# A change to a kernel

A Trainium2 kernel in Tile for eight cores. Each change is traced through the code before it is run; then its result is given, and at the end why.

## The inputs

From the reference program:

~~~python
D_MODEL = 1024
BATCH = 1
SEQ = 1024
DEPTH = 1
N_MIXERS = 2
N_META = 16
FOX_HEADS = 16
FOX_HEAD_DIM = D_MODEL // FOX_HEADS
FOX_Q_BLOCK = 128
HGRN_EXPAND = 128
HGRN_HEADS = D_MODEL // HGRN_EXPAND
HGRN_DK = HGRN_EXPAND
HGRN_DV = D_MODEL // HGRN_HEADS
HGRN_CHUNK = 64
FFN_HIDDEN = -(-8 * D_MODEL // (3 * 256)) * 256
N_FOX = (DEPTH + N_MIXERS - 1) // N_MIXERS
N_HGRN = DEPTH // N_MIXERS
EPS = 1e-6
kernel_name = "fox_hgrn2_interleaved_meta_trunk"
_drawn_inputs = setup_float32
def setup_float32(seed: int = 0) -> dict:
    key = jax.random.key(0)
    ks = jax.random.split(key, 18)
    D = D_MODEL
    nrm = lambda k, shape, fan: jax.random.normal(k, shape, jnp.float32) * fan ** -0.5
    gain = lambda k, shape: 1.0 + 0.02 * jax.random.normal(k, shape, jnp.float32)
    return {
        "x": jax.random.normal(ks[0], (BATCH, SEQ, D), jnp.float32),
        "meta_tokens": jax.random.normal(ks[1], (N_META, D), jnp.float32),
        "attn_norm": gain(ks[2], (DEPTH, D)),
        "ffn_norm": gain(ks[3], (DEPTH, D)),
        "final_norm": gain(ks[4], (D,)),
        "fox_w_in": nrm(ks[5], (N_FOX, D, 4 * D + FOX_HEADS), D),
        "fox_b_f": jax.random.uniform(ks[6], (N_FOX, FOX_HEADS), jnp.float32, 1.0, 4.0),
        "fox_q_norm": gain(ks[7], (N_FOX, FOX_HEAD_DIM)),
        "fox_k_norm": gain(ks[8], (N_FOX, FOX_HEAD_DIM)),
        "fox_w_out": nrm(ks[9], (N_FOX, D, D), D),
        "hgrn_w_in": nrm(ks[10], (N_HGRN, D, 4 * D), D),
        "hgrn_lower_bounds": 0.1 * jax.random.normal(ks[11], (DEPTH, D), jnp.float32),
        "hgrn_g_norm": gain(ks[12], (N_HGRN, HGRN_DV)),
        "hgrn_w_out": nrm(ks[13], (N_HGRN, D, D), D),
        "ffn_w_in": nrm(ks[14], (DEPTH, D, 2 * FFN_HIDDEN), D),
        "ffn_w_out": nrm(ks[15], (DEPTH, FFN_HIDDEN, D), FFN_HIDDEN),
    }
def setup_float32(seed=0):
    import zlib
    import numpy as np
    out = dict(_drawn_inputs(seed))
    spreads = {}
    factors = {'meta_tokens': 3.561,
     'attn_norm': 8.0,
     'ffn_norm': 4.117,
     'final_norm': 2.873,
     'fox_q_norm': 8.0,
     'fox_k_norm': 8.0}
    for name, (base, spread) in spreads.items():
        noise = np.random.default_rng([zlib.crc32(name.encode()), seed]).standard_normal(out[name].shape)
        drawn = base * np.exp(spread * noise) if base else spread * noise
        out[name] = __import__('jax').numpy.asarray(drawn.astype(out[name].dtype))
    for name, factor in factors.items():
        out[name] = (out[name] * factor).astype(out[name].dtype)
    return out
def setup_inputs():
    return {k: jnp.asarray(v).astype(jnp.bfloat16) for k, v in setup_float32(0).items()}
~~~

## The kernel

This version passes the check below.

~~~python
import concourse.bass as bass
import concourse.tile as tile
from concourse import mybir
from concourse.kernels.custom_comms.operand import DstId, remote_transfer
from concourse.libnrt import PhysicalAddress, get_dma_mask_from_physical, logical_to_physical_core_id
BF, F16, F32 = mybir.dt.bfloat16, mybir.dt.float16, mybir.dt.float32
ACT = mybir.ActivationFunctionType
ALU = mybir.AluOpType
AX = mybir.AxisListType
D = 1024
KT = 8
NT = 8
HID = 2816
HB = 22
EPS = 1e-6
NA = 69
CS = 16.0
ORDER = """
Z0 Z1 Z2 S2 R2 S1 G W1a Z3 Z4 W1b W1c S0 W1d Z5 R1 Z6 R0 Q1 F1 Z7 S4 Q2 S3 N1 W2a W2b W2c Z8 W2d F2 R4 Q4 F4 R3 N2 Q3 Q0
S8 S6 V3 N4 F0 F3 V1 R8 R6 S5 L0 S7 N0 Q6 N3 F6 R5 Q5 R7 C0 q00 N6 F5 V4 N5 Q8 M K00 Q7 F7 K01 F8 N8 q01 L1 N7 V2 a_0 V5
b_0 a_1 a_2 a_3 b_1 b_2 b_3 q11 g0 C1 b_4 e_0 a_4 q10 b_5 K10 V7 a_5 c_0 c_1 K11 c_2 c_3 a_6 e_1 c_4 V6 c_5 b_6 c_6 A_0
A_1 c_7 c_8 B_0 V8 c_9 e_2 A_2 g1 e_3 A_3 e_4 c_10 B_1 d_0 B_2 e_5 A_4 C_0 A_5 B_3 C_1 A_6 e_6 B_4 d_1 C_2 E_0 d_2 d_3
C_3 E_1 d_4 B_5 C_4 B_6 C_5 C_6 C_7 E_2 d_5 d_6 E_3 C_8 C_9 D_0 D_1 E_4 E_5 C_10 D_2 D_3 E_6 D_4 D_5 E_7 O0 D_6 O1
"""
ENGINES = """
S0=DVE S1=DVE V1=ACT S2=DVE V2=ACT S3=ACT V3=DVE S4=DVE V4=ACT S5=DVE V5=ACT S6=ACT V6=ACT S7=ACT V7=ACT S8=DVE V8=ACT
w1_0=ACT w1_1=ACT w1_2=DVE w1_3=DVE w1_4=ACT w1_5=DVE w1_6=POOL w1_7=ACT w2_0=ACT w2_1=DVE w2_2=DVE w2_3=DVE w2_4=DVE
w2_5=ACT w2_6=ACT w2_7=ACT K00=DVE q00=ACT K01=ACT q01=ACT K10=ACT q10=ACT K11=ACT q11=ACT ma=ACT mb=DVE mc=DVE md=DVE
me=DVE O0=ACT O1=DVE V0=DVE
"""
def input_shard_spec():
    return {}
def kernel(tc, ins, outs):
    nc = tc.nc
    x = ins["x"][0]
    meta = ins["meta_tokens"]
    w_in = ins["fox_w_in"][0]
    out = outs[0][0]
    cpool = tc.sbuf_pool(name="const", bufs=1)
    work = tc.sbuf_pool(name="work", bufs=2)
    pp = tc.psum_pool(name="psum", bufs=1)
    with cpool as cp, work as wk, pp as ps:
        def bank(dt=F32, tag="bk", bufs=6):
            return ps.tile([128, 512 if dt == F32 else 1024], dt, name=tag, tag=tag, bufs=bufs)
        hT = [cp.tile([128, KT, 512], BF, name="w8", tag="w8", bufs=16) for _ in range(2)]
        hTm = cp.tile([128, KT, 16], BF, name="hTm")
        g12 = cp.tile([8, 128], BF, name="g12")
        nc.gpsimd.dma_start(out=g12[:], in_=ins["attn_norm"][0].rearrange("(kt p) -> kt p", p=128))
        nc.sync.dma_start_transpose(out=hT[0][:, :, 0:256], in_=x[0:256, :])
        pid_w = nc.scalar.partition_id()
        wraw = cp.tile([128, KT, 516], BF, name="wraw", tag="wraw_act")
        w_src = w_in[:, 0:4 * D].rearrange("(kt p) (s c) -> p kt s c", p=128, s=4)
        def load_w(s, c0):
            nc.scalar.dma_start(out=wraw[:, :, c0:c0 + 128], in_=w_src[:, :, s, bass.ds(pid_w * 128, 128)])
        load_w(0, 0)
        load_w(1, 130)
        nc.sync.dma_start_transpose(out=hTm[:], in_=meta[:, :])
        nc.scalar.dma_start(
            out=wraw[:, :, 128:130],
            in_=w_in[:, bass.ds(pid_w * 2 + 4 * D, 2)].rearrange("(kt p) n -> p kt n", p=128))
        nc.sync.dma_start_transpose(out=hT[0][:, :, 256:512], in_=x[256:512, :])
        load_w(2, 258)
        nc.sync.dma_start_transpose(out=hT[1][:], in_=x[512:1024, :])
        nc.scalar.preload_act_table_set("natural_log_exp_and_others")
        load_w(3, 386)
        pid = nc.sync.partition_id()
        bfb = cp.tile([128, 2], BF, name="bfb")
        nc.sync.dma_start(out=bfb[:], in_=ins["fox_b_f"][0:1, bass.ds(pid * 2, 2)].broadcast_to([128, 2]))
        gqk = cp.tile([64, 2], BF, name="gqk")
        nc.sync.dma_start(out=gqk[:, 0:1], in_=ins["fox_q_norm"][0].rearrange("(p o) -> p o", o=1))
        nc.sync.dma_start(out=gqk[:, 1:2], in_=ins["fox_k_norm"][0].rearrange("(p o) -> p o", o=1))
        wfi_src = ins["ffn_w_in"][0].rearrange("(kt p) n -> p kt n", p=128)
        wfo_src = ins["ffn_w_out"][0].rearrange("(b p) n -> p b n", p=128)
        wo_src = ins["fox_w_out"][0].rearrange("(kt p) n -> p kt n", p=128)
        wfi, wfo, wo = {}, [], []
        def load_wfi(b):
            if b < 20:
                for a, o in enumerate((0, HID)):
                    t = cp.tile([128, KT, 512], BF, name="w8", tag="w8", bufs=16)
                    nc.sync.dma_start(out=t[:], in_=wfi_src[:, :, o + b * 128:o + b * 128 + 512])
                    for j in range(4):
                        wfi[a, b + j] = (t, j * 128)
                return
            t = cp.tile([128, KT, 512], BF, name="w8", tag="w8", bufs=16)
            for a, o in enumerate((0, HID)):
                nc.sync.dma_start(out=t[:, :, a * 256:(a + 1) * 256], in_=wfi_src[:, :, o + 20 * 128:o + 22 * 128])
                for j in range(2):
                    wfi[a, 20 + j] = (t, a * 256 + j * 128)
        def load_rows(src, lst, b, e):
            t = cp.tile([128, 4, D], BF, name="w8", tag="w8", bufs=16)
            nc.sync.dma_start(out=t[:, 0:e - b, :], in_=src[:, b:e, :])
            lst.extend((t, j) for j in range(e - b))
        load_wfi(0)
        load_rows(wo_src, wo, 0, 4)
        load_rows(wo_src, wo, 4, 8)
        xown = cp.tile([128, D], BF, name="xown")
        nc.sync.dma_start(out=xown[:], in_=x[bass.ds(pid * 128, 128), :])
        gffn = cp.tile([128, D], BF, name="gffn")
        nc.sync.dma_start(out=gffn[:], in_=ins["ffn_norm"][0:1, :].broadcast_to([128, D]))
        for b in range(4, HB, 4):
            load_wfi(b)
        gfin = cp.tile([128, D], BF, name="gfin")
        nc.sync.dma_start(out=gfin[:], in_=ins["final_norm"].rearrange("(o n) -> o n", o=1).broadcast_to([128, D]))
        for b in range(0, HB, 4):
            load_rows(wfo_src, wfo, b, min(HB, b + 4))
        zz = cp.tile([128, 256], BF, name="zz")
        nc.vector.memset(zz[:], 0.0)
        ones_f = cp.tile([128, 128], F32, name="ones_f")
        nc.gpsimd.memset(ones_f[:], 1.0)
        ones_b = cp.tile([128, 1], BF, name="ones_b")
        nc.gpsimd.memset(ones_b[:], 1.0)
        ident = cp.tile([128, 128], F16, name="ident")
        identb = cp.tile([128, 128], BF, name="identb")
        for t in (identb, ident):
            nc.gpsimd.affine_select(out=t[:], in_=ones_f[:], pattern=[[-1, 128]], compare_op=ALU.is_equal,
                                    fill=0.0, base=0, channel_multiplier=1)
        neg_f = cp.tile([128, 128], F32, name="neg_f")
        nc.gpsimd.memset(neg_f[:], -1.0 / CS)
        upper = cp.tile([128, 128], F32, name="upper")
        nc.gpsimd.affine_select(out=upper[:], in_=neg_f[:], pattern=[[1, 128]], compare_op=ALU.is_ge,
                                fill=0.0, base=0, channel_multiplier=-1)
        zero_f = cp.tile([128, 128], F32, name="zero_f")
        nc.gpsimd.memset(zero_f[:], 0.0)
        mqk = cp.tile([128, 128], BF, name="mqk")
        nc.gpsimd.affine_select(out=mqk[:], in_=zero_f[:], pattern=[[-1, 128]], compare_op=ALU.is_ge,
                                fill=-1e30, base=0, channel_multiplier=1)
        mkq = cp.tile([128, 128], BF, name="mkq")
        nc.gpsimd.affine_select(out=mkq[:], in_=zero_f[:], pattern=[[1, 128]], compare_op=ALU.is_ge,
                                fill=-1e30, base=0, channel_multiplier=-1)
        expo = cp.tile([128, 4], F32, name="expo")
        nc.gpsimd.memset(expo[:], -0.5)
        g1 = cp.tile([128, KT], F32, name="g1")
        fbuf = cp.tile([128, 2, 9], F32, name="fbuf")
        nc.vector.memset(fbuf[:, :, 0], 1e4)
        logf = cp.tile([128, 2, 9], F32, name="logf")
        pre = cp.tile([128, 2, 10], F32, name="pre")
        nc.vector.memset(pre[:, :, 0], 0.0)
        cneg = cp.tile([128, 2, 9], F32, name="cneg")
        vaug = cp.tile([128, 9, 130], BF, name="vaug")
        nc.vector.memset(vaug[:, :, 64:65], 1.0)
        qk = cp.tile([128, 9, 4, 72], F16, name="qk")
        nc.gpsimd.memset(qk[:, :, 0:2, 64:66], 0.0)
        nc.gpsimd.memset(qk[:, :, 0:2, 66:69], CS)
        nc.gpsimd.memset(qk[:, :, 2:4, 64:66], CS)
        kgain = cp.tile([128, 1], F32, name="kgain")
        nc.gpsimd.memset(kgain[:], 1.0)
        wg = cp.tile([128, KT, 514], F16, name="wg", tag="wg_hy")
        def gains(dst):
            pt = bank(BF)
            nc.tensor.transpose(pt[:, 0:8], g12[:], identb[0:8, 0:8])
            nc.vector.tensor_copy(dst[:], pt[:, 0:8])
        on = dict(t.split("=") for t in ENGINES.split())
        def scaled(which, out, in_, scale):
            if on[which] == "ACT":
                nc.scalar.activation(out=out, in_=in_, func=ACT.Copy, scale=scale)
            else:
                eng = nc.vector if on[which] == "DVE" else nc.gpsimd
                eng.tensor_scalar(out=out, in0=in_, scalar1=scale, scalar2=None, op0=ALU.mult)
        def copied(which, out, in_):
            if on[which] == "ACT":
                nc.scalar.copy(out, in_)
            else:
                nc.vector.tensor_copy(out, in_)
        def scale_w(w, z):
            c0, c1 = ((0, 258), (258, 514))[w - 1]
            for kt in (2 * z, 2 * z + 1):
                scaled(f"w{w}_{kt}", wg[:, kt, c0:c1], wraw[:, kt, c0:c1], g1[:, kt:kt + 1])
        qT = [cp.tile([128, 1024], F16, name=f"qT{h}", tag=f"qT{h}") for h in range(2)]
        kT = [cp.tile([128, 1024], F16, name=f"kT{h}", tag=f"kT{h}") for h in range(2)]
        kTm = cp.tile([128, 2, 16], F16, name="kTm")
        for t in (kTm, kT[0], qT[0], kT[1], qT[1]):
            nc.vector.memset(t[64:128], 0.0)
        sig = cp.tile([128, 8, 128], F32, name="sig")
        obuf = cp.tile([128, 8, 128], BF, name="obuf")
        oT = cp.tile([128, 1024], BF, name="oT")
        st_ = {}
        def busy(n, src=None):
            src = zz if src is None else src
            b = bank()
            for _ in range(n):
                nc.tensor.matmul(b[:, 0:256], lhsT=zz[:, 0:128], rhs=src[:, 0:256], start=True, stop=True)
        def rows(i):
            return 16 if i == 0 else 128
        def xT(i, kt, n=1):
            if i == 0:
                return hTm[:, kt, :] if n == 1 else hTm[:, kt:kt + n, :]
            t0 = (i - 1) % 4 * 128
            h = hT[(i - 1) // 4]
            return h[:, kt, t0:t0 + 128] if n == 1 else h[:, kt:kt + n, t0:t0 + 128]
        def a_square(i):
            sx = wk.tile([128, KT, 128], BF, name="sx", tag="sx", bufs=4)
            o, a = sx[:, :, 0:rows(i)], xT(i, 0, KT)
            if on[f"S{i}"] == "ACT":
                nc.scalar.activation(out=o, in_=a, func=ACT.Square)
            else:
                eng = nc.vector if on[f"S{i}"] == "DVE" else nc.gpsimd
                eng.tensor_tensor(out=o, in0=a, in1=a, op=ALU.mult)
            st_["x", i] = sx
        def a_stat(i):
            p, sx = rows(i), st_["x", i]
            b = bank()
            for kt in range(KT):
                nc.tensor.matmul(b[0:p, 0:1], lhsT=sx[:, kt, 0:p], rhs=ones_b[:], start=(kt == 0), stop=(kt == KT - 1))
            r = wk.tile([128, 4], F32, name="r", tag="r", bufs=9)
            nc.vector.tensor_scalar(out=r[0:p, 3:4], in0=b[0:p, 0:1], scalar1=1.0 / D, scalar2=EPS, op0=ALU.mult, op1=ALU.add)
            nc.gpsimd.tensor_tensor(out=r[0:p, 0:1], in0=r[0:p, 3:4], in1=expo[0:p, 0:1], op=ALU.pow)
            nc.gpsimd.tensor_scalar(out=r[0:p, 1:2], in0=r[0:p, 3:4], scalar1=EPS, scalar2=None, op0=ALU.mult)
            if i:
                nc.gpsimd.tensor_scalar(out=r[0:p, 2:3], in0=r[0:p, 0:1], scalar1=-1.0, scalar2=None, op0=ALU.mult)
            st_["r", i] = r
        def values(i, v):
            p, r = rows(i), st_["r", i]
            scaled(f"V{i}" if i else "V0", vaug[0:p, i, :].rearrange("p (h d) -> p h d", d=65)[:, :, 0:64],
                   v.rearrange("p (h d) -> p h d", d=64), r[0:p, 0:1])
        def a_projqk(i):
            p, r = rows(i), st_["r", i]
            c0, nh = (0, 4) if i else (128, 2)
            pj = bank()
            for kt in range(KT):
                nc.tensor.matmul(pj[0:p, 0:258], lhsT=xT(i, kt), rhs=wg[:, kt, c0:c0 + 258], start=(kt == 0), stop=(kt == KT - 1))
            if i:
                pj4 = pj[0:p, 0:260].rearrange("p (s c) -> p s c", c=130)[:, :, 0:128].rearrange("p s (a d) -> p s a d", d=64)
                f = pj[0:p, 128:130]
            else:
                pj4 = pj[0:p, 2:130].rearrange("p (s a d) -> p s a d", s=1, d=64)
                f = pj[0:p, 0:2]
            sq = wk.tile([128, 4, 64], F32, name="sq", tag="sq", bufs=2)
            nc.scalar.activation(out=sq[0:p, 0:nh].rearrange("p (s a) d -> p s a d", a=2), in_=pj4, func=ACT.Square)
            if i == 0:
                values(0, pj[0:p, 130:258])
            s4 = wk.tile([128, 4], F32, name="s4", tag="s4", bufs=9)
            nc.vector.reduce_sum(s4[0:p, 0:nh], sq[0:p, 0:nh], axis=AX.X)
            r4 = wk.tile([128, 4], F32, name="r4", tag="r4", bufs=9)
            tmp = wk.tile([128, 4], F32, name="rs_tmp", tag="rs_tmp", bufs=9)
            nc.gpsimd.tensor_scalar(out=tmp[0:p, 0:nh], in0=s4[0:p, 0:nh], scalar1=1.0 / 64, scalar2=r[0:p, 1:2], op0=ALU.mult, op1=ALU.add)
            nc.gpsimd.tensor_tensor(out=r4[0:p, 0:nh], in0=tmp[0:p, 0:nh], in1=expo[0:p, 0:nh], op=ALU.pow)
            st_["p", i] = (pj4, r4, f)
        def a_forget(i):
            p, r, f = rows(i), st_["r", i], st_["p", i][2]
            nc.vector.scalar_tensor_tensor(out=fbuf[0:p, :, i], in0=f, scalar=r[0:p, 0:1], in1=bfb[0:p, :], op0=ALU.mult, op1=ALU.add)
        def a_projv(i):
            pj = bank()
            for kt in range(KT):
                nc.tensor.matmul(pj[:, 0:256], lhsT=xT(i, kt), rhs=wg[:, kt, 258:514], start=(kt == 0), stop=(kt == KT - 1))
            values(i, pj[:, 0:128])
            nc.scalar.activation(out=sig[:, i - 1, :], in_=pj[:, 128:256], func=ACT.Exp, scale=st_["r", i][:, 2:3])
        def a_norm(i):
            p, nh = rows(i), 4 if i else 2
            pj4, r4, _ = st_["p", i]
            nc.vector.tensor_tensor(out=qk[0:p, i, 4 - nh:4, 0:64].rearrange("p (s a) d -> p s a d", a=2), in0=pj4,
                                    in1=r4[0:p, 0:nh].rearrange("p (s a) -> p s a", a=2).unsqueeze(3).broadcast_to([p, nh // 2, 2, 64]), op=ALU.mult)
        def a_logf(lo, i):
            n = i + 1 - lo
            z = fbuf[:, :, lo:i + 1]
            la = wk.tile([128, 2, 5], F32, name="la", tag="la", bufs=2)
            nc.scalar.activation(out=la[:, :, 0:n], in_=z, func=ACT.Abs)
            nc.scalar.activation(out=la[:, :, 0:n], in_=la[:, :, 0:n], func=ACT.Exp, scale=-1.0)
            nc.scalar.activation(out=la[:, :, 0:n], in_=la[:, :, 0:n], func=ACT.Ln, bias=1.0)
            nc.vector.scalar_tensor_tensor(out=logf[:, :, lo:i + 1], in0=z, scalar=0.0, in1=la[:, :, 0:n], op0=ALU.min, op1=ALU.subtract)
            for h in range(2):
                nc.vector.tensor_tensor_scan(out=pre[:, h, lo + 1:i + 2], data0=ones_f[:, 0:n], data1=logf[:, h, lo:i + 1],
                                             initial=pre[:, h, lo:lo + 1], op0=ALU.mult, op1=ALU.add)
        def a_cumsum(lo, i):
            pc = bank()
            pcv = pc[:, 0:18].rearrange("p (h a) -> p h a", h=2)[:, :, lo:i + 1]
            nc.tensor.matmul(pcv, lhsT=upper[:], rhs=logf[:, :, lo:i + 1], start=True, stop=False)
            nc.tensor.matmul(pcv, lhsT=neg_f[:], rhs=pre[:, :, lo:i + 1], start=False, stop=True)
            kc = [qk[:, lo:i + 1, 2:4, 66 + lv].rearrange("p a h -> p h a") for lv in range(3)]
            cn = cneg[:, :, lo:i + 1]
            nc.vector.tensor_copy(kc[0], pcv)
            nc.vector.tensor_tensor(out=kc[1], in0=pcv, in1=kc[0], op=ALU.subtract)
            nc.vector.tensor_tensor(out=cn, in0=pcv, in1=kc[0], op=ALU.subtract)
            nc.vector.tensor_tensor(out=kc[2], in0=cn, in1=kc[1], op=ALU.subtract)
        def a_kTm():
            nc.vector.scalar_tensor_tensor(out=kgain[0:64, :], in0=gqk[:, 0:1], scalar=0.125, in1=gqk[:, 1:2], op0=ALU.mult, op1=ALU.mult)
            pt = bank(F16)
            for h in range(2):
                nc.tensor.transpose(pt[0:NA, h * 16:(h + 1) * 16], qk[0:16, 0, 2 + h, 0:NA], ident[0:16, 0:16])
            nc.vector.tensor_scalar(out=kTm[0:NA].rearrange("p h t -> p (h t)"), in0=pt[0:NA, 0:32], scalar1=kgain[0:NA, :], scalar2=None, op0=ALU.mult)
        def a_qT(g, h):
            pt = bank(F16)
            for j in range(4):
                nc.tensor.transpose(pt[0:NA, j * 128:(j + 1) * 128], qk[:, 1 + 4 * g + j, h, 0:NA], ident[:])
            copied(f"q{g}{h}", qT[h][0:NA, g * 512:g * 512 + 512], pt[0:NA, 0:512])
        def a_kT(g, h):
            pt = bank(F16)
            for j in range(4):
                nc.tensor.transpose(pt[0:NA, j * 128:(j + 1) * 128], qk[:, 1 + 4 * g + j, 2 + h, 0:NA], ident[:])
            scaled(f"K{g}{h}", kT[h][0:NA, g * 512:g * 512 + 512], pt[0:NA, 0:512], kgain[0:NA, :])
        def gate(g):
            s = sig[:, 4 * g:4 * g + 4, :]
            nc.scalar.activation(out=s, in_=s, func=ACT.Ln, bias=1.0)
            nc.scalar.activation(out=s, in_=s, func=ACT.Exp, scale=-1.0)
        def p1(u, h, t0, nt):
            mx = wk.tile([128, 4, 3], F32, name="mx", tag="mx", bufs=5)
            pm = bank()
            for j in range(nt):
                i = t0 + j
                nc.tensor.matmul(pm[:, j * 16:(j + 1) * 16], lhsT=qT[h][:, i * 128:(i + 1) * 128], rhs=kTm[:, h, :], start=True, stop=True)
            nc.vector.reduce_max(mx[:, 0:nt, 0], pm[:, 0:nt * 16].rearrange("p (j k) -> p j k", k=16), axis=AX.X)
            yield
            for j in range(nt):
                i = t0 + j
                n = (i + 1) * 128
                lq = qT[h][:, i * 128:(i + 1) * 128]
                for a in range(0, n, 512):
                    e = min(n, a + 512)
                    b = bank()
                    nc.tensor.matmul(b[:, 0:e - a], lhsT=lq, rhs=kT[h][:, a:e], start=True, stop=e != n)
                    if e == n:
                        nc.tensor.matmul(b[:, e - a - 128:e - a], lhsT=identb[:], rhs=mqk[:], start=False, stop=True)
                    nc.vector.reduce_max(mx[:, j, 1 + a // 512:2 + a // 512], b[:, 0:e - a], axis=AX.X)
                    yield
            m = wk.tile([128, 4], F32, name="m", tag="m", bufs=5)
            nc.vector.reduce_max(m[:, 0:nt], mx[:, 0:nt, 0:2 + t0 // 4], axis=AX.X)
            nm = wk.tile([128, 4, 2], F16, name="nm", tag="nm", bufs=5)
            nc.vector.tensor_scalar(out=nm[:, 0:nt, 0], in0=m[:, 0:nt], scalar1=-1.0 / CS, scalar2=None, op0=ALU.mult)
            nc.vector.scalar_tensor_tensor(out=nm[:, 0:nt, 1], in0=m[:, 0:nt], scalar=-1.0 / CS, in1=nm[:, 0:nt, 0], op0=ALU.mult, op1=ALU.subtract)
            yield
            pt = bank(F16)
            for j in range(nt):
                nc.tensor.transpose(pt[64:66, j * 128:(j + 1) * 128], nm[:, j, :], ident[:])
            copied("m" + u, qT[h][64:66, t0 * 128:(t0 + nt) * 128], pt[64:66, 0:nt * 128])
            yield
        def p2(h, t0, nt):
            v0, W = 64 * h, nt * 128
            po = bank(F32, "po", 2)
            pov = po[:].rearrange("p (i n) -> p i n", n=128)
            qc = qT[h][:, t0 * 128:t0 * 128 + W]
            n_left = [nt + t0 * nt + nt * (nt + 1) // 2]
            def pv(parts):
                for (j, w, q0, off) in parts:
                    kp = w.shape[0]
                    for i4 in range(q0 // 128, nt):
                        n_left[0] -= 1
                        nc.tensor.matmul(pov[:, i4, 0:65], lhsT=w[:, off + i4 * 128 - q0:off + i4 * 128 - q0 + 128],
                                         rhs=vaug[0:kp, j, v0:v0 + 65], start=(j == 0 and i4 == 0), stop=(n_left[0] == 0))
            b = bank()
            nc.tensor.matmul(b[0:16, 0:W], lhsT=kTm[:, h, :], rhs=qc, start=True, stop=True)
            pTm = wk.tile([16, 512], BF, name="pTm", tag="pTm", bufs=5)
            nc.scalar.activation(out=pTm[:, 0:W], in_=b[0:16, 0:W], func=ACT.Exp)
            todo = [[(0, pTm, 0, 0)]]
            yield
            per = 512 // W
            groups = [tuple(range(j, j + per)) for j in range(0, t0, per)]
            groups += [(t0,), (t0 + 1, t0 + 3), (t0 + 2,)] if nt == 4 else [(t0, t0 + 1)]
            for grp in groups:
                b = bank()
                off, parts = 0, []
                pT = wk.tile([128, 512], BF, name="pT", tag="pT", bufs=9)
                for j in grp:
                    q0 = max(0, 128 * (j - t0))
                    n = W - q0
                    diag_ = j >= t0
                    nc.tensor.matmul(b[:, off:off + n], lhsT=kT[h][:, j * 128:(j + 1) * 128], rhs=qc[:, q0:W], start=True, stop=not diag_)
                    if diag_:
                        nc.tensor.matmul(b[:, off:off + 128], lhsT=identb[:], rhs=mkq[:], start=False, stop=True)
                    parts.append((j + 1, pT, q0, off))
                    off += n
                nc.scalar.activation(out=pT[:, 0:off], in_=b[:, 0:off], func=ACT.Exp)
                todo.append(parts)
                if len(todo) > 2:
                    pv(todo.pop(0))
                yield
            for t in todo:
                pv(t)
                yield
            assert n_left[0] == 0
            dcol, d0 = (64, 0) if h == 0 else (0, 1)
            rd = wk.tile([128, 4], F32, name="rd", tag="rd", bufs=5)
            nc.vector.reciprocal(rd[:, 0:nt], pov[:, 0:nt, dcol])
            for i4 in range(nt):
                i = t0 + i4
                nc.vector.scalar_tensor_tensor(out=obuf[:, i, 64 * h:64 * h + 64], in0=pov[:, i4, d0:d0 + 64], scalar=rd[:, i4:i4 + 1],
                                               in1=sig[:, i, 64 * h:64 * h + 64], op0=ALU.mult, op1=ALU.mult)
            yield
        def o_transpose(c):
            pt = bank(BF)
            for i4 in range(4):
                nc.tensor.transpose(pt[:, i4 * 128:(i4 + 1) * 128], obuf[:, 4 * c + i4, :], identb[:])
            copied(f"O{c}", oT[:, c * 512:(c + 1) * 512], pt[:, 0:512])
        units = dict(a=(0, 0, 4), b=(1, 0, 4), c=(0, 4, 4), d=(1, 4, 2), e=(1, 6, 2))
        gens = {u: p1(u, *v) for u, v in units.items()}
        gens.update((u.upper(), p2(*v)) for u, v in units.items())
        spans = ((0, 4), (5, 8))
        steps = dict(G=lambda: gains(g1), M=a_kTm)
        for i in range(9):
            steps.update({f"S{i}": lambda i=i: a_square(i), f"R{i}": lambda i=i: a_stat(i), f"Q{i}": lambda i=i: a_projqk(i),
                          f"N{i}": lambda i=i: a_norm(i), f"F{i}": lambda i=i: a_forget(i), f"V{i}": lambda i=i: a_projv(i)})
        for w in (1, 2):
            for z in range(4):
                steps[f"W{w}{'abcd'[z]}"] = lambda w=w, z=z: scale_w(w, z)
        for g in range(2):
            steps.update({f"L{g}": lambda g=g: a_logf(*spans[g]), f"C{g}": lambda g=g: a_cumsum(*spans[g]),
                          f"g{g}": lambda g=g: gate(g), f"O{g}": lambda g=g: o_transpose(g)})
            for h in range(2):
                steps.update({f"K{g}{h}": lambda g=g, h=h: a_kT(g, h), f"q{g}{h}": lambda g=g, h=h: a_qT(g, h)})
        with tc.manual_schedule(engines={mybir.EngineType.PE, mybir.EngineType.DVE, mybir.EngineType.Activation, mybir.EngineType.Pool}):
            for name in ORDER.split():
                if name[0] == "Z":
                    busy(3)
                elif name[1:2] == "_":
                    next(gens[name[0]])
                else:
                    steps[name]()
            orow = cp.tile([128, 8, 128], BF, name="orow")
            with tc.collective(replica_groups=[list(range(8))], shared_outs=[orow[:]], sems=1) as cc:
                (recv,) = cc.sems
                inc = cc.remote_dma_broadcast_einops(orow[:], oT[:].rearrange("p (s t) -> p s t", s=8), remote_sem=recv, rearrange="R p S t -> S p R t")
                cc.wait_inc(recv, inc, acquire=[orow[:]])
        hy = cp.tile([128, 2, 2, 512], F32, name="hy", tag="wg_hy")
        h1, y = hy[:, 0], hy[:, 1]
        hg = cp.tile([128, 2, 512], BF, name="hg", tag="qT0")
        hfT = cp.tile([128, KT, 128], F16, name="hfT", tag="qT1")
        ss2 = cp.tile([128, 4], F32, name="ss2")
        rr = cp.tile([128, 4], F32, name="rr")
        def square(src, k):
            jk = wk.tile([128, 512], BF, name="jk2", tag="jk2", bufs=1)
            nc.scalar.activation(out=jk[:, 0:src.shape[1]], in_=src, func=ACT.Square, accum_out=ss2[:, k:k + 1])
        def fold(k, init):
            nc.vector.tensor_scalar(out=rr[:, k:k + 1], in0=ss2[:, k:k + 1], scalar1=1.0 / D, scalar2=init, op0=ALU.mult, op1=ALU.add)
        def root(k):
            nc.scalar.activation(out=rr[:, k:k + 1], in_=rr[:, k:k + 1], func=ACT.Sqrt)
            nc.vector.reciprocal(rr[:, k:k + 1], rr[:, k:k + 1])
        with tc.manual_schedule(engines={mybir.EngineType.PE, mybir.EngineType.DVE, mybir.EngineType.Activation}):
            busy(16)
            for a in range(2):
                b = bank()
                for kt in range(KT):
                    nc.tensor.matmul(b[:], lhsT=orow[:, kt, :], rhs=wo[kt][0][:, wo[kt][1], a * 512:(a + 1) * 512], start=(kt == 0), stop=(kt == KT - 1))
                nc.vector.tensor_tensor(out=h1[:, a, :], in0=b[:], in1=xown[:, a * 512:(a + 1) * 512], op=ALU.add)
                square(h1[:, a, :], a)
                if a == 0:
                    nc.scalar.preload_act_table(ACT.Sqrt)
                    fold(0, EPS)
                nc.vector.tensor_tensor(out=hg[:, a, :], in0=h1[:, a, :], in1=gffn[:, a * 512:(a + 1) * 512], op=ALU.mult)
            busy(20)
            fold(1, rr[:, 0:1])
            root(1)
            diag = wk.tile([128, 128], F16, name="diag", tag="diag", bufs=1)
            nc.vector.tensor_scalar(out=diag[:], in0=ident[:], scalar1=rr[:, 1:2], scalar2=None, op0=ALU.mult)
            for a in range(2):
                b = bank()
                for j in range(4):
                    nc.tensor.matmul(b[:, j * 128:(j + 1) * 128], lhsT=hg[:, a, j * 128:(j + 1) * 128], rhs=diag[:], start=True, stop=True)
                bv = b[:].rearrange("p (k t) -> p k t", t=128)
                if a:
                    nc.scalar.copy(hfT[:, 4:8, :], bv)
                else:
                    nc.vector.tensor_copy(hfT[:, 0:4, :], bv)
            busy(4)
            act = cp.tile([128, HB, 128], BF, name="act", tag="wraw_act")
            for b0 in range(0, HB, 4):
                n = min(4, HB - b0)
                b = (bank(), bank())
                for j in range(n):
                    for a, o in enumerate((0, HID)):
                        wt, w0 = wfi[a, b0 + j]
                        for kt in range(KT):
                            nc.tensor.matmul(b[a][:, j * 128:(j + 1) * 128], lhsT=wt[:, kt, w0:w0 + 128], rhs=hfT[:, kt, :], start=(kt == 0), stop=(kt == KT - 1))
                sg = wk.tile([128, 512], F32, name="sg", tag="sx", bufs=4)
                nc.scalar.activation(out=sg[:, 0:n * 128], in_=b[0][:, 0:n * 128], func=ACT.Silu)
                nc.vector.tensor_tensor(out=act[:, b0:b0 + n, :], in0=b[1][:, 0:n * 128].rearrange("p (j t) -> p j t", t=128),
                                        in1=sg[:, 0:n * 128].rearrange("p (j t) -> p j t", t=128), op=ALU.mult)
            nc.scalar.preload_act_table(ACT.Sqrt)
            yv, hv = y.rearrange("p a n -> p (a n)"), h1.rearrange("p a n -> p (a n)")
            yo = cp.tile([128, 1024], BF, name="yo", tag="kT0")
            cols = ((0, 512), (512, 896), (896, 1024))
            for k, (n0, n1) in enumerate(cols):
                b = bank()
                for k_ in range(HB):
                    nc.tensor.matmul(b[:, 0:n1 - n0], lhsT=act[:, k_, :], rhs=wfo[k_][0][:, wfo[k_][1], n0:n1], start=(k_ == 0), stop=(k_ == HB - 1))
                nc.vector.tensor_tensor(out=yv[:, n0:n1], in0=b[:, 0:n1 - n0], in1=hv[:, n0:n1], op=ALU.add)
                square(yv[:, n0:n1], k)
                nc.vector.tensor_tensor(out=hv[:, n0:n1], in0=yv[:, n0:n1], in1=gfin[:, n0:n1], op=ALU.mult)
                fold(k, rr[:, k - 1:k] if k else EPS)
            root(2)
            for q in (2, 3):
                nc.vector.tensor_scalar(out=yo[:, q * 256:q * 256 + 256], in0=hv[:, q * 256:q * 256 + 256], scalar1=rr[:, 2:3], scalar2=None, op0=ALU.mult)
                q -= 2
                nc.scalar.activation(out=yo[:, q * 256:q * 256 + 256], in_=hv[:, q * 256:q * 256 + 256], func=ACT.Copy, scale=rr[:, 2:3])
        every = [cp.tile([128, 8, 512], BF, name="w8", tag="w8", bufs=16) for _ in range(2)]
        part = [every[q // 2][:, :, (q % 2) * 256:(q % 2) * 256 + 256] for q in range(4)]
        order = (2, 0, 3, 1)
        with tc.collective(replica_groups=[list(range(8))], shared_outs=[e[:] for e in every], sems=4) as cc:
            for arm in tc.SwitchCoreId([mybir.EngineType.Pool], n=256):
                rank = arm.logical % 8
                phys = [logical_to_physical_core_id(arm.logical - rank + r, arm.node_id_4, trn_type="TRN2") for r in range(8)]
                pa = PhysicalAddress.from_phys(phys[0], node_id=arm.node_id_4)
                mask = [get_dma_mask_from_physical(p, phys[0]) for p in phys]
                for q in order:
                    cc.remote_dma_fused([remote_transfer(
                        dst_ids=[DstId(rid=pa.rid, pnc=pa.pnc)], dma_engine_mask=mask[rank], remote_sem=cc.sems[q].sem,
                        src=yo[:, q * 256:q * 256 + 256], dst=part[q][:, rank, :])])
                if rank == 0:
                    for q in order:
                        cc.wait_inc(cc.sems[q], sum(m.bit_count() for m in mask), acquire=[part[q]])
        with tc.If(pid == 0):
            for q in order:
                nc.sync.dma_start(out=out.rearrange("(r p) f -> p r f", p=128)[:, :, q * 256:q * 256 + 256], in_=part[q])
~~~

## The check

Each version is built for the chip and then run in the instruction-level simulator with its race detector on. The run must end, and the outputs must be finite and agree with the reference within bounds. A version can fail by a data race, a semaphore race, a deadlock, NaN or inf, wrong values, a read of memory that it has not written, or a refusal by the build. The simulator fills memory that was never written with NaN and refuses most reads of bytes that still belong to an earlier tile. Tile gives a tile its slot at its first write; tiles of one tag take their slots in the order in which the code first writes them, while other ready work may be reordered; a deadlock over slots is found when the kernel is built.

## Change 1, to the kernel above

~~~diff
--- before.py
+++ after.py
@@ -16,11 +16,12 @@
 NA = 69
 CS = 16.0
 ORDER = """
-Z0 Z1 Z2 S2 R2 S1 G W1a Z3 Z4 W1b W1c S0 W1d Z5 R1 Z6 R0 Q1 F1 Z7 S4 Q2 S3 N1 W2a W2b W2c Z8 W2d F2 R4 Q4 F4 R3 N2 Q3 Q0
-S8 S6 V3 N4 F0 F3 V1 R8 R6 S5 L0 S7 N0 Q6 N3 F6 R5 Q5 R7 C0 q00 N6 F5 V4 N5 Q8 M K00 Q7 F7 K01 F8 N8 q01 L1 N7 V2 a_0 V5
-b_0 a_1 a_2 a_3 b_1 b_2 b_3 q11 g0 C1 b_4 e_0 a_4 q10 b_5 K10 V7 a_5 c_0 c_1 K11 c_2 c_3 a_6 e_1 c_4 V6 c_5 b_6 c_6 A_0
-A_1 c_7 c_8 B_0 V8 c_9 e_2 A_2 g1 e_3 A_3 e_4 c_10 B_1 d_0 B_2 e_5 A_4 C_0 A_5 B_3 C_1 A_6 e_6 B_4 d_1 C_2 E_0 d_2 d_3
-C_3 E_1 d_4 B_5 C_4 B_6 C_5 C_6 C_7 E_2 d_5 d_6 E_3 C_8 C_9 D_0 D_1 E_4 E_5 C_10 D_2 D_3 E_6 D_4 D_5 E_7 O0 D_6 O1
+Z0 Z1 Z2 S2 R2 S1 G W1a Z3 Z4 W1b W1c S0 W1d Z5 R1 Z6 R0 Q1 F1 Z7 S4 Q2 S3 P N1 W2a W2b W2c Z8 W2d F2 R4 Q4 F4 R3 N2 Q3
+Q0 P S8 S6 V3 N4 F0 F3 V1 R8 R6 S5 L0 P S7 N0 Q6 N3 F6 R5 Q5 R7 C0 q00 P N6 F5 V4 N5 Q8 M K00 Q7 P F7 K01 F8 N8 q01 L1
+N7 V2 a_0 V5 b_0 a_1 P a_2 a_3 b_1 b_2 b_3 q11 g0 C1 b_4 e_0 a_4 q10 P b_5 K10 V7 a_5 c_0 c_1 K11 c_2 c_3 a_6 e_1 c_4 V6
+P c_5 b_6 c_6 A_0 A_1 c_7 c_8 B_0 V8 P c_9 e_2 A_2 g1 e_3 A_3 e_4 c_10 B_1 d_0 B_2 P e_5 A_4 C_0 A_5 B_3 C_1 A_6 e_6 B_4
+d_1 C_2 E_0 d_2 d_3 C_3 P E_1 d_4 B_5 C_4 B_6 C_5 C_6 C_7 E_2 d_5 d_6 E_3 P C_8 C_9 D_0 D_1 E_4 E_5 C_10 D_2 D_3 E_6 D_4
+D_5 E_7 O0 D_6 O1
 """
 ENGINES = """
 S0=DVE S1=DVE V1=ACT S2=DVE V2=ACT S3=ACT V3=DVE S4=DVE V4=ACT S5=DVE V5=ACT S6=ACT V6=ACT S7=ACT V7=ACT S8=DVE V8=ACT
@@ -58,14 +59,14 @@
         nc.scalar.dma_start(
             out=wraw[:, :, 128:130],
             in_=w_in[:, bass.ds(pid_w * 2 + 4 * D, 2)].rearrange("(kt p) n -> p kt n", p=128))
+        bfb = cp.tile([128, 2], BF, name="bfb")
+        nc.scalar.dma_start(out=bfb[:], in_=ins["fox_b_f"][0:1, bass.ds(pid_w * 2, 2)].broadcast_to([128, 2]))
         nc.sync.dma_start_transpose(out=hT[0][:, :, 256:512], in_=x[256:512, :])
         load_w(2, 258)
         nc.sync.dma_start_transpose(out=hT[1][:], in_=x[512:1024, :])
         nc.scalar.preload_act_table_set("natural_log_exp_and_others")
         load_w(3, 386)
         pid = nc.sync.partition_id()
-        bfb = cp.tile([128, 2], BF, name="bfb")
-        nc.sync.dma_start(out=bfb[:], in_=ins["fox_b_f"][0:1, bass.ds(pid * 2, 2)].broadcast_to([128, 2]))
         gqk = cp.tile([64, 2], BF, name="gqk")
         nc.sync.dma_start(out=gqk[:, 0:1], in_=ins["fox_q_norm"][0].rearrange("(p o) -> p o", o=1))
         nc.sync.dma_start(out=gqk[:, 1:2], in_=ins["fox_k_norm"][0].rearrange("(p o) -> p o", o=1))
@@ -73,36 +74,37 @@
         wfo_src = ins["ffn_w_out"][0].rearrange("(b p) n -> p b n", p=128)
         wo_src = ins["fox_w_out"][0].rearrange("(kt p) n -> p kt n", p=128)
         wfi, wfo, wo = {}, [], []
-        def load_wfi(b):
+        prefetch = []
+        def block(shape=(128, KT, 512)):
+            t = cp.tile(list(shape), BF, name="w8", tag="w8", bufs=16)
+            nc.vector.memset(t[:, 0, 0:1], 0.0)
+            return t
+        def load_wfi(a, b):
+            t = block()
             if b < 20:
-                for a, o in enumerate((0, HID)):
-                    t = cp.tile([128, KT, 512], BF, name="w8", tag="w8", bufs=16)
-                    nc.sync.dma_start(out=t[:], in_=wfi_src[:, :, o + b * 128:o + b * 128 + 512])
-                    for j in range(4):
-                        wfi[a, b + j] = (t, j * 128)
+                nc.sync.dma_start(out=t[:], in_=wfi_src[:, :, a * HID + b * 128:a * HID + b * 128 + 512])
+                for j in range(4):
+                    wfi[a, b + j] = (t, j * 128)
                 return
-            t = cp.tile([128, KT, 512], BF, name="w8", tag="w8", bufs=16)
             for a, o in enumerate((0, HID)):
                 nc.sync.dma_start(out=t[:, :, a * 256:(a + 1) * 256], in_=wfi_src[:, :, o + 20 * 128:o + 22 * 128])
                 for j in range(2):
                     wfi[a, 20 + j] = (t, a * 256 + j * 128)
         def load_rows(src, lst, b, e):
-            t = cp.tile([128, 4, D], BF, name="w8", tag="w8", bufs=16)
+            t = block((128, 4, D))
             nc.sync.dma_start(out=t[:, 0:e - b, :], in_=src[:, b:e, :])
             lst.extend((t, j) for j in range(e - b))
-        load_wfi(0)
-        load_rows(wo_src, wo, 0, 4)
-        load_rows(wo_src, wo, 4, 8)
         xown = cp.tile([128, D], BF, name="xown")
+        gffn = cp.tile([128, D], BF, name="gffn")
+        gfin = cp.tile([128, D], BF, name="gfin")
         nc.sync.dma_start(out=xown[:], in_=x[bass.ds(pid * 128, 128), :])
-        gffn = cp.tile([128, D], BF, name="gffn")
         nc.sync.dma_start(out=gffn[:], in_=ins["ffn_norm"][0:1, :].broadcast_to([128, D]))
+        nc.sync.dma_start(out=gfin[:], in_=ins["final_norm"].rearrange("(o n) -> o n", o=1).broadcast_to([128, D]))
+        prefetch += [lambda: load_wfi(0, 0), lambda: load_wfi(1, 0), lambda: load_rows(wo_src, wo, 0, 4), lambda: load_rows(wo_src, wo, 4, 8)]
         for b in range(4, HB, 4):
-            load_wfi(b)
-        gfin = cp.tile([128, D], BF, name="gfin")
-        nc.sync.dma_start(out=gfin[:], in_=ins["final_norm"].rearrange("(o n) -> o n", o=1).broadcast_to([128, D]))
+            prefetch += [lambda a=a, b=b: load_wfi(a, b) for a in range(2 if b < 20 else 1)]
         for b in range(0, HB, 4):
-            load_rows(wfo_src, wfo, b, min(HB, b + 4))
+            prefetch.append(lambda b=b: load_rows(wfo_src, wfo, b, min(HB, b + 4)))
         zz = cp.tile([128, 256], BF, name="zz")
         nc.vector.memset(zz[:], 0.0)
         ones_f = cp.tile([128, 128], F32, name="ones_f")
@@ -397,7 +399,9 @@
                 steps.update({f"K{g}{h}": lambda g=g, h=h: a_kT(g, h), f"q{g}{h}": lambda g=g, h=h: a_qT(g, h)})
         with tc.manual_schedule(engines={mybir.EngineType.PE, mybir.EngineType.DVE, mybir.EngineType.Activation, mybir.EngineType.Pool}):
             for name in ORDER.split():
-                if name[0] == "Z":
+                if name == "P":
+                    prefetch.pop(0)()
+                elif name[0] == "Z":
                     busy(3)
                 elif name[1:2] == "_":
                     next(gens[name[0]])
@@ -430,6 +434,9 @@
                     nc.tensor.matmul(b[:], lhsT=orow[:, kt, :], rhs=wo[kt][0][:, wo[kt][1], a * 512:(a + 1) * 512], start=(kt == 0), stop=(kt == KT - 1))
                 nc.vector.tensor_tensor(out=h1[:, a, :], in0=b[:], in1=xown[:, a * 512:(a + 1) * 512], op=ALU.add)
                 square(h1[:, a, :], a)
+                if a == 0:
+                    while prefetch:
+                        prefetch.pop(0)()
                 if a == 0:
                     nc.scalar.preload_act_table(ACT.Sqrt)
                     fold(0, EPS)
~~~

### Trace

**1. The diff, hunk by hunk.**
- ORDER gains steps named `P`; every other step name stays in the same sequence.
- `bfb` moves from the sync queue to the scalar queue, indexed by `pid_w` in place of `pid`.
- `load_wfi` now takes `(a, b)`; a new `block()` allocates a `w8` tile (bufs=16) and writes one column of it with `nc.vector.memset(t[:, 0, 0:1], 0.0)`. `load_rows` uses it too.
- `xown`, `gffn` and `gfin` are loaded together, ahead of all weights.
- The loads become closures in the list `prefetch`.
- The schedule loop runs `prefetch.pop(0)()` for each `P`.
- In the second manual schedule, after `square(h1[:, a, :], a)` at `a == 0`, `while prefetch` drains the rest.

**2. `bfb`.** The source is `ins["fox_b_f"][0:1, bass.ds(pid_w * 2, 2)]`. `pid_w = nc.scalar.partition_id()` is set before that line and is the scalar engine's own value, already used by `load_w`. The shape stays [128, 2]. `a_forget` reads `bfb` later under the same name, and Tile derives the wait from that access. Closed.

**3. `xown`, `gffn`, `gfin`.** Each is a separate const tile with its own tag, and each is written once by a sync DMA with the old source. `pid` is assigned above them. Their first readers are in the second schedule, or later for `gfin`. The move changes only queue order. Closed.

**4. Is the memset legal, and does the DMA race with it?** The target is one BF column in SBUF at the start of the row, which is legal for VectorE. For a (128, 8, 512) tile it is element (0, 0); for (128, 4, 1024) it is also (0, 0). Both shapes occupy 8192 bytes per partition, so the slot size is unchanged. The DMA that follows overwrites the same bytes, and Tile tracks that write-after-write, so the DMA waits for the memset. The last row block has `e - b` = 2 and writes `t[:, 0:2, :]`; readers use only j = 0 and 1. The b = 20 gate/up block writes columns 0:256 and 256:512, covering the tile. No unwritten byte is read.

**5. How many blocks are there?** The list begins with 4 entries: `wfi(0,0)`, `wfi(1,0)`, `wo` rows 0-3, `wo` rows 4-7. The loop over b = 4, 8, 12, 16 adds two each, giving 8 more, and b = 20 adds one: 13. The `wfo` loop over b = 0, 4, 8, 12, 16, 20 adds 6: 19. The two `hT` tiles share the tag, so 21 tiles pass through 16 slots before `every` is allocated.

**6. How many are popped in the first schedule?** The `P` steps come after S3, Q0, L0, q00, Q7, a_1, q10, V6, V8, B_2, C_3 and E_3: 12. With `hT[0]` and `hT[1]`, that makes 14 of 16 slots. None of these 12 memsets needs a release. Block 1 takes the third slot, block 6 the eighth, block 12 the fourteenth. `wo` (blocks 3 and 4) is filled well before the output projection, so the Python lists `wo` and `wfi` are populated for their readers so far. No stall occurs here.

**7. The drain at `a == 0`.** Seven blocks remain, 13 to 19: `wfi(0,20)` as block 13, then the six `wfo` blocks.
- Blocks 13 and 14 take the two slots never used.
- Blocks 15 and 16 can take the slots of `hT[0]` and `hT[1]`, whose last readers (`Q8`, `V8` and earlier projections) lie in the first schedule.
- Blocks 17 and 18 need two more releases. Is one available? The `wo` tiles are read again by the `a = 1` matmuls, which stand later in the code. Those are PE instructions that need `orow`, `wo` and a bank; with 6 `bk` banks they do not need a later DVE result. PE can run them while DVE waits, so the two `wo` slots can be released. This pair closes.

**8. Block 19.** All other slots now hold the 11 `wfi` tiles (blocks 1, 2, 5 to 13) and the five `wfo` blocks 14 to 18: 11 + 5 = 16, full. Which tile could be released for it? Each `wfi` tile is read by `lhsT=wt[:, kt, w0:w0 + 128], rhs=hfT[:, kt, :]` in the FFN loop. `hfT[:, 0:4, :]` is written by `nc.vector.tensor_copy`, and the matmuls before that use `diag`, written by `nc.vector.tensor_scalar`, and `hg[:, 0, :]`, also written by DVE. The `wfo` tiles are read later still, after `act`, which DVE also writes.

**9. Can DVE reach those instructions first?** The memset of block 19 is a DVE instruction written before `fold(0, EPS)`, the `a = 1` add, `diag` and the `hfT` copy. The block is `tc.manual_schedule(engines={PE, DVE, Activation})`, which names DVE, so its stream follows the written order. The memset is also the tile's first write, where the slot is taken. So the memset waits for a `wfi` release, the release waits for FFN matmuls, those wait for `hfT`, and `hfT` waits for DVE instructions behind the memset. That is a cycle.

**10. Did the old code have the same cycle?** There the first write of the nineteenth block was `nc.sync.dma_start`. The sync engine is not among the manual engines, and only its queue waited for the release of `wfi(0,0)`; DVE carried on. The number of tiles is the same 21. The difference is the engine and place of the first write.

**11. Does the placement of `P` matter?** The drain empties the list at `a == 0` whatever the number of `P` steps, so all 19 first writes precede the FFN on DVE. The count in step 6 could be off without touching the cycle.

**12. Weighing.** Steps 2 to 4 leave no race, no unwritten read and no illegal operand. The one fault is the slot cycle at the nineteenth block, certain under the written DVE order, and the build looks for deadlocks over slots. It depends on manual order being kept for DVE. The forecast is a deadlock, most likely reported while the kernel is built.

Verdict before the run: it deadlocks (chance of passing: 4 in 100).

### Result

The version deadlocked.

~~~text
concourse.bass_interp.DeadlockException: Deadlock detected!
Tile w8_1259 (needed by I-1260, InstMemset from kernel.py::80) is waiting for a slot of tag 'w8' (without tag= or offset=, a tile's tag is its name) of pool 'const' (bufs=16); all of that tag's slots are held by w8_1027, w8_1109, w8_1240, w8_1244, w8_1247, w8_1250, w8_1253, w8_1256, w8_320, w8_419, w8_633, w8_699, w8_756, w8_833, w8_882, w8_950.
If the tiles on a line above must be live at the same time, raise bufs= for their tag or give some of them another tag.
Core 0, ins I-1261, InstDMACopy from kernel.py::95 deadlocked waiting for instruction I-1260, InstMemset from kernel.py::80 to complete in instruction I-1261
Core 0, ins I-1263, InstTensorScalarPtr from kernel.py::425 deadlocked waiting for instruction I-1260, InstMemset from kernel.py::80 to start in instruction I-1263
Core 0, ins I-1264, InstTensorTensor from kernel.py::443 deadlocked waiting for instruction I-1263, InstTensorScalarPtr from kernel.py::425 to start in instruction I-1264
Core 0, ins I-1274, InstTensorTensor from kernel.py::435 deadlocked waiting for instruction I-1264, InstTensorTensor from kernel.py::443 to start in instruction I-1274
Core 0, ins I-1276, InstActivation from kernel.py::423 deadlocked waiting for instruction I-1274, InstTensorTensor from kernel.py::435 to complete in instruction I-1276
Core 0, ins I-1277, InstTensorTensor from kernel.py::443 deadlocked waiting for instruction I-1274, InstTensorTensor from kernel.py::435 to complete in instruction I-1277
Core 0, ins I-1299, InstTensorScalarPtr from kernel.py::425 deadlocked waiting for instruction I-1263, InstTensorScalarPtr from kernel.py::425 to complete in instruction I-1299
Core 0, ins I-1299, InstTensorScalarPtr from kernel.py::425 deadlocked waiting for instruction I-1276, InstActivation from kernel.py::423 to complete in instruction I-1299
[cut]
~~~

## Trying a fix

Steps 8 and 9 found this: I-1260, the memset of `w8_1259`, is block 19's. The holders are six blocks drained at `a == 0` (`w8_1240` to `w8_1256`) and ten older `wfi` tiles. Block 19's first write must stand behind the first FFN group's DVE multiply.

~~~diff
--- before.py
+++ after.py
@@ -436,5 +436,5 @@
                 square(h1[:, a, :], a)
                 if a == 0:
-                    while prefetch:
+                    while len(prefetch) > 1:
                         prefetch.pop(0)()
                 if a == 0:
@@ -470,4 +470,6 @@
                 nc.vector.tensor_tensor(out=act[:, b0:b0 + n, :], in0=b[1][:, 0:n * 128].rearrange("p (j t) -> p j t", t=128),
                                         in1=sg[:, 0:n * 128].rearrange("p (j t) -> p j t", t=128), op=ALU.mult)
+                if prefetch:
+                    prefetch.pop(0)()
             nc.scalar.preload_act_table(ACT.Sqrt)
             yv, hv = y.rearrange("p a n -> p (a n)"), h1.rearrange("p a n -> p (a n)")
~~~

The drain writes blocks 13 to 18, which the message shows all holding slots. Block 19 follows the `b0 = 0` multiply; the last readers of `wfi(0,0)` and `wfi(1,0)` precede it on PE, so a slot can come free. `wfo[20]` and `wfo[21]` enter the list before the output loop. The later `every` tiles need two more `wfi` releases, which the FFN supplies. A fault hidden behind the deadlock is the remaining risk, and it looks small. Chance of passing: 90 in 100.

The patched version passed the check.

The run confirms that the two hunks together remove the deadlock and pass the check. It tests neither hunk alone, and the patched version was not run on a chip. The patch cures the fault and gives up only the drain point of block 19. "must stand behind the first FFN group's DVE multiply" is too strong: directly after the `hfT` copy on DVE, the `b0 = 0` matmuls could already free a slot.

## Why change 1 failed

A tile takes its slot at its first write, and a manual schedule that names DVE keeps it in written order. A first write on DVE may therefore wait only for releases that need no later DVE work. Tile's slot rule and the waiting instructions in the message show this. In the kernel before the change `nc.sync.dma_start` was the first write, so only the sync queue waited and DVE carried on.

On a chip. The build stops while the instructions are being ordered, so no program exists and nothing reaches a chip.

On a chip. The build stops while the instructions are being ordered, so no program exists and nothing reaches a chip.

The trace in hindsight. The forecast was right, and by the real cause. Steps 8 and 9 decided it.

Step 3 is false in one place: "or later for `gfin`". The multiply by `gfin[:, n0:n1]` stands inside the second manual schedule. Step 1's "ahead of all weights" is too wide: `load_w` starts the `fox_w_in` loads above them on the scalar queue, so they come ahead of the prefetched weights only.

Step 12 left open whether DVE keeps written order; the message settles it, with I-1263 waiting for I-1260 to start. Step 7's conclusion that blocks 17 and 18 get their slots is borne out too: `w8_1253` and `w8_1256` hold slots, and the patched version, which still drains both at `a == 0`, passed.

To carry over. When a tile's first write moves from a DMA queue to a compute engine under a manual schedule, count the slots at that point and check that whatever frees the needed one does not depend on later instructions of that same engine.
